# A change to a kernel

A Trainium2 kernel in raw Bass. Each change is traced through the code before it is run; then its result is given, and at the end why.

## The inputs

From the reference program:

~~~python
D_MODEL = 1024
BATCH = 1
SEQ = 1024
DEPTH = 1
HEAD_DIM = 64
POOL_WINDOWS = (2, 4, 8, 16)
POOL_GROUP_DIM = D_MODEL // 16
POOL_DIM = len(POOL_WINDOWS) * POOL_GROUP_DIM
ATTN_GROUPS = ((128, 1), (512, 4), (2048, 16))
N_ATTN_HEADS = (D_MODEL - POOL_DIM) // HEAD_DIM
HEADS_PER_GROUP = N_ATTN_HEADS // len(ATTN_GROUPS)
ATTN_DIM = N_ATTN_HEADS * HEAD_DIM
D_MIX = POOL_DIM + ATTN_DIM
D_IN = POOL_DIM + 3 * ATTN_DIM
D_FF = 64 * int(math.ceil(8 * D_MODEL / (3 * 64)))
RMS_EPS = 1e-6
kernel_name = "hymba_pool_dilated_alibi_macaron"
_drawn_inputs = setup_inputs
def setup_inputs(seed: int = 0) -> dict:
    key = jax.random.key(seed)
    ks = jax.random.split(key, 20)
    f32 = jnp.float32
    def nrm(k, shape, fan_in):
        return jax.random.normal(k, shape, f32) * (fan_in ** -0.5)
    def gain(k, n):
        return 1.0 + 0.02 * jax.random.normal(k, (DEPTH, n), f32)
    return {
        "x": jax.random.normal(ks[0], (BATCH, SEQ, D_MODEL), f32),
        "g_ffn1_pre": gain(ks[1], D_MODEL),
        "w1_gate": nrm(ks[2], (DEPTH, D_MODEL, D_FF), D_MODEL),
        "w1_up": nrm(ks[3], (DEPTH, D_MODEL, D_FF), D_MODEL),
        "w1_down": nrm(ks[4], (DEPTH, D_FF, D_MODEL), D_FF),
        "g_ffn1_post": gain(ks[5], D_MODEL),
        "g_mix_pre": gain(ks[6], D_MODEL),
        "w_in": nrm(ks[7], (DEPTH, D_MODEL, D_IN), D_MODEL),
        "w_pool_lin": nrm(ks[8], (DEPTH, len(POOL_WINDOWS), POOL_GROUP_DIM, POOL_GROUP_DIM), POOL_GROUP_DIM),
        "pool_scale": gain(ks[9], POOL_DIM),
        "w_out": nrm(ks[10], (DEPTH, D_MIX, D_MODEL), D_MIX),
        "g_mix_post": gain(ks[11], D_MODEL),
        "g_ffn2_pre": gain(ks[12], D_MODEL),
        "w2_gate": nrm(ks[13], (DEPTH, D_MODEL, D_FF), D_MODEL),
        "w2_up": nrm(ks[14], (DEPTH, D_MODEL, D_FF), D_MODEL),
        "w2_down": nrm(ks[15], (DEPTH, D_FF, D_MODEL), D_FF),
        "g_ffn2_post": gain(ks[16], D_MODEL),
    }
def setup_inputs(seed=0):
    import zlib
    import numpy as np
    out = dict(_drawn_inputs(seed))
    spreads = {}
    factors = {'g_ffn1_pre': 3.802,
     'g_ffn1_post': 5.631,
     'g_mix_pre': 3.698,
     'pool_scale': 12.003,
     'g_mix_post': 11.96,
     'g_ffn2_pre': 20.5,
     'g_ffn2_post': 36.563}
    for name, (base, spread) in spreads.items():
        noise = np.random.default_rng([zlib.crc32(name.encode()), seed]).standard_normal(out[name].shape)
        drawn = base * np.exp(spread * noise) if base else spread * noise
        out[name] = __import__('jax').numpy.asarray(drawn.astype(out[name].dtype))
    for name, factor in factors.items():
        out[name] = (out[name] * factor).astype(out[name].dtype)
    return out
~~~

## The kernel

This version passes the check below. Parts that the changes do not touch are left out, as marked.

~~~python
from contextlib import ExitStack
import numpy as np
import concourse.bass as bass
from concourse import mybir
F32 = mybir.dt.float32
F32R = mybir.dt.float32r
ALU = mybir.AluOpType
ACT = mybir.ActivationFunctionType
AX = mybir.AxisListType
P = 128
SEQ, D = 1024, 1024
HALF = SEQ // 2
HT = HALF // P
NT = SEQ // P
DT = D // P
FF = 64 * -(-8 * D // (3 * 64))
HEAD = 64
NGROUP, HPG = 3, 4
# ... lines 19 to 26 left out
NTILES = NGROUP * NT
PAD = max(POOL_WINDOWS) // 2
# ... lines 29 to 31 left out
GP, PAIRS, PROD, HALF_D = 10, 11, 7, DT // 2
# ... lines 33 to 35 left out
X_T, Y_T, Z_T = range(3)
# ... lines 37 to 40 left out
G_STEPS, D_STEPS = M_STEPS + 6, PAIRS * PROD
# ... lines 42 to 60 left out
TURN1_BANK, TURN2_BANK = (6, 0, 2, 4), (2, 0, 2, 6)
# ... lines 62 to 65 left out
T_DOWN = [(B22,), (B21, "+", B22), (B21, "-", B11), (B12, "-", B22), (B21,), (B11,), (B12,)]
# ... lines 67 to 79 left out
RING, ST = 6, 6
RAW_SLOTS = 4
IN_UNITS = (POOL_DIM + 3 * N_HEADS * HEAD) // P
OUT_UNITS = DT
OUT_TILES = [(0, 1), (2, 3, 4), (5, 6, 7)]
# ... lines 85 to 87 left out
IN_U0, OUT_U0, STEPS_ALL = [_starts[2], _starts[3]], _starts[4], _starts[-1]
D_SLOT = (1, 2, 0)
_groups = [2 + 6 * a + 2 * g + e for g in range(NGROUP) for a in range(3) for e in range(2)]
# ... lines 91 to 98 stand in the diff
SCHEDULE = {
    (6, "mid"): [("step", 0)],
    (7, "mid"): [("step", 1)], (7, "end"): [("step", 2)],
    (8, "end"): [("v", b) for b in range(0, 4)],
# ... lines 103 to 105 left out
    (11, "mid"): [("step", 6)], (11, "end"): [("step", 7)],
    (12, "end"): [("step", 8)],
    (13, "mid"): [("step", 9)], (13, "end"): [("step", 10)],
    (14, "mid"): [("v", 8)], (14, "end"): [("v", 9)],
# ... lines 110 to 131 stand in the diff
def natural(ap, g, c):
    if g == 0:
        return ap[:, c * HALF:(c + 1) * HALF]
    d = DILATION[g]
    n = d // 2
    return ap.rearrange("p (l r) -> p r l", r=d)[:, c * n:(c + 1) * n, :]
def as_permuted(ap, g):
    if g == 0:
        return ap
    return ap.rearrange("p (r l) -> p r l", r=DILATION[g] // 2)
def own_half(dst, src, g, c):
    if g == 0:
        return dst[:, c * HALF:(c + 1) * HALF], src
    d = DILATION[g]
    n = HALF // d
    return (dst.rearrange("p (r l) -> p r l", r=d)[:, :, c * n:(c + 1) * n], src.rearrange("p (l r) -> p r l", r=d))
def layer_program(nc, io, out, xs1, xs2):
    hd = nc.dram_tensor("hd_dram", (PROD, PAIRS, P, HALF), F32).ap()
    ctx = ExitStack()
    with ctx:
        def sb(name, shape, dt=F32):
            return ctx.enter_context(nc.sbuf_tensor(name, shape, dt))
        def over(kb, name, shape, dt=F32):
            with ExitStack() as st:
                if kb:
                    st.enter_context(nc.sbuf_tensor("in_front_of_" + name, [P, 256 * kb], F32))
                return st.enter_context(nc.sbuf_tensor(name, shape, dt))
        def sem(name):
            return ctx.enter_context(nc.semaphore(name))
        ident = sb("ident", [P, P])
        distance = sb("distance", [P, 3 * 2 * P + P])
        edge = sb("edge", [P, 2, 2 * PAD])
        pool_scale = sb("pool_scale", [P, 2])
# ... lines 165 to 172 stand in the diff
        den_sum = sb("den_sum", [P, NT * HPG])
        raw = sb("raw", [P, RAW_SLOTS, D])
        x_buf = over(0, "x_buf", [P, 2, D])
        probs = over(0, "probs", [P, 2, HPG, 2 * P])
# ... lines 177 to 179 left out
        with ExitStack() as st:
            st.enter_context(nc.sbuf_tensor("in_front_of_wins", [P, 4 * D], F32))
            wins = [st.enter_context(nc.sbuf_tensor(f"win{n}", [P, PAD + SEQ], F32)) for n in (0, 1)]
# ... lines 183 to 187 left out
        g_pre_r = over(76, "g_pre_r", [P, D])
# ... lines 189 to 216 left out
        u_pad = over(136, "u_pad", [P, 2, PAD + SEQ])
        with ExitStack() as st:
            st.enter_context(nc.sbuf_tensor("in_front_of_probsT", [P, 136 * 256 + 2 * (PAD + SEQ)], F32))
            probsT = st.enter_context(nc.sbuf_tensor("probsT", [P, 2, 2, HPG * P], F32))
# ... lines 221 to 227 stand in the diff
        junk_ps = ps[:, 6:8, :].rearrange("p a b -> p (a b)")
        u_loaded = [sem(f"u_loaded{n}") for n in range(2)]
# ... lines 230 to 252 left out
        s3_done = sem("s3_done")
# ... lines 254 to 286 left out
        xlo_done = sem("xlo_done")
# ... lines 288 to 290 left out
        tr_dve = sem("tr_dve")
        q_zeroed = sem("q_zeroed")
        s_done = sem("s_done")
        biased = sem("biased")
        smax_done = sem("smax_done")
        exp_done = sem("exp_done")
# ... lines 297 to 299 left out
        pv_done = sem("pv_done")
        o_done = sem("o_done")
# ... lines 302 to 377 left out
        def x_split(q, part):
            i = q % NT
            cols = bass.ds(i % HT * P, P)
            if Q_MIX <= q < Q_FFN[1]:
                return [xe[i // HT][:, part, 4 * b:4 * b + 4, cols] for b in (0, 1)]
            ops = (OP_A11, OP_A12) if i < HT else (OP_A21, OP_A22)
            return [xg[:, o, part, :, cols] for o in ops]
        def x_turned(bank, b):
            return ps[:, bank + b, :].rearrange("p (a c) -> p a c", a=HALF_D)
        def x_stored(eng, r):
            eng.wait_ge(x_out[r % 2], 16 * (r // 2 + 1))
        def tr_copied(eng, b):
            on_act = TR_ON_ACT[b]
            eng.wait_ge(tr_act if on_act else tr_dve, sum(1 for a in TR_ON_ACT[:b + 1] if a == on_act))
        def copy_v(copy, v):
            b = V_NO[v]
            bank = ps[:, TR_BANK[b], :]
            if 4 <= v < 8:
                c = v - 4
                n = 2 if c < 3 else 1
                copy(b, v_mid[:, 2 * c:2 * c + n, :].rearrange("p a b -> p (a b)"), bank[:, 0:n * HPG * HEAD])
            else:
# ... lines 400 to 410 stand in the diff
        def scale_out(eng, g, w):
            n = HPG // 2
            o = o_all[:, g * NT:(g + 1) * NT, w * P:(w + 1) * P].rearrange("p t (h e) -> p t h e", e=HEAD)
# ... lines 414 to 417 left out
        def _(sp):
            def load_tail(p, t):
                if p:
                    sp.wait_ge(lo_done, G0[1] + t - RAW_SLOTS + 1)
                dst = raw[:, t, :].rearrange("p (a f) -> p a f", a=DT)
                for c, name in enumerate((("gate",), ("up",), ("gate", "up"))[t]):
                    w = io[f"w{p + 1}_{name}"].rearrange("(a p) f -> p a f", p=P)
                    if t == Z_T:
                        sp.dma_start(dst[:, :, c * TAIL:(c + 1) * TAIL], w[:, :, TAIL0 + P:FF]).then_inc(tail_in[t], 16)
                    else:
                        sp.dma_start(dst, w[:, :, TAIL0:TAIL0 + P]).then_inc(tail_in[t], 16)
# ... lines 429 to 537 left out
        def _(act):
# ... lines 539 to 571 left out
            def hi_proj(u):
                k = u - IN_U0[0]
                act.wait_ge(p_loaded[k % RAW_SLOTS], 16 * (k // RAW_SLOTS + 1))
                if u < OUT_U0 + 2:
                    act.wait_ge(used, D0[0] + D_STEPS - 2 + k if k < 2 else u - 1)
                elif u == OUT_U0 + 2:
                    act.wait_ge(pool_step, POOL_STEPS)
                    act.wait_ge(s_done, NTILES)
                else:
                    act.wait_ge(used, u - 2)
                act.activation(big(out_slot(u), 0), raw[:, k % RAW_SLOTS, :], ACT.Copy)\
                   .then_inc(hi_done if u < OUT_U0 else w_hi_done, 1)
# ... lines 584 to 790 left out
            def project_in(hf):
                u0 = IN_U0[hf]
                for l in range(IN_UNITS):
# ... lines 794 to 800 left out
                    if hf == 0 and t < HT:
                        if k == 0:
                            if t == 0:
                                act.wait_ge(xlo_done, Q_MIX + HT)
# ... lines 805 to 817 left out
                    if col < 2:
# ... lines 819 to 822 left out
                        dst = u_pad[:, col, PAD + hf * HALF:PAD + (hf + 1) * HALF]
                    else:
# ... lines 825 to 829 left out
                        dst = (q_all, k_all, vT)[a][:, 2 * g + e, :]
                        dst, src = own_half(dst, src, g, hf)
                    act.activation(dst, src, ACT.Copy, scale=scale).then_inc(z_evac, 1)
                    if hf == 1:
                        items(SCHEDULE.get((l, "end"), []))
            def tr_copy(b, dst, src):
                act.wait_ge(tr_done, b + 1)
                act.activation(dst, src, ACT.Copy).then_inc(tr_act, 1)
            def exps(n):
                act.wait_ge(smax_done, n + 1)
# ... lines 840 to 847 stand in the diff
                    if what == "step":
                        if 0 <= n - 2 < 2 * NT:
                            act.wait_ge(pT_done, n - 1)
                            act.activation(probsT[:, n % 2, 0, :], ps[:, 4, :], ACT.Copy).then_inc(pT_act, 1)
                        if n < NTILES:
# ... lines 853 to 859 stand in the diff
                        act.wait_ge(tr_done, b + 1)
                        act.activation(mixT[:, tt, c * HALF:(c + 1) * HALF], ps[:, TR_BANK[b], :], ACT.Copy,
                                       scale=pool_scale[:, tt:tt + 1]).then_inc(tr_act, 1)
                    elif what == "v" and TR_ON_ACT[V_NO[n]]:
                        copy_v(tr_copy, n)
                    elif what == "stat" and TR_ON_ACT[n]:
                        copy_stat(tr_copy, n)
            def copy_turned(l):
                for c, b in enumerate(TURNED_IN[l]):
# ... lines 869 to 887 stand in the diff
                    for b in POOL_NO[2 * n:2 * n + 2] if n < 2 else TURNED_IN[n]:
                        tr_copied(act, b)
                act.wait_ge(used, OUT_U0 + n - 2)
                x = mixT[:, n % OUT_UNITS, tiles[0] * P:(tiles[-1] + 1) * P]
                act.activation(hs_out[0][:, n % 3, 0:x.shape[-1]], x, ACT.Copy).then_inc(hi_done, 1)
            def out_hi(n):
                hi_proj(OUT_U0 + n)
                out_x_hi(n)
            def evac_mix(part):
                for b, i in enumerate(OUT_TILES[part]):
                    if b < len(OUT_TILES[part]) - 1:
                        act.wait_ge(mix_fin, sum(len(t) - 1 for t in OUT_TILES[:part]) + b + 1)
                    else:
                        act.wait_ge(used, OUT_U0 + OUT_UNITS * (part + 1))
                    act.activation(y_tile(i)[:, 0:HALF], ps[:, 2 * b, :], ACT.Copy).then_inc(mix_act, 1)
            def project_out():
                x_load(R_MIX)
                x_load(R_MIX + 1)
# ... lines 906 to 917 stand in the diff
                        if n == OUT_SQ2[i]:
                            x_store(R_MIX + i)
                            x_load(R_MIX + i + 2)
                            sq2(Q_FFN[1] + i, junk_f[:, :])
# ... lines 922 to 939 left out
            act.dma_start(g_pre_r[:, :], io["g_ffn1_pre"].to_broadcast([P, D])).then_inc(g0_in, 16)
            act.dma_start(ident[:, :], io["ident"]).then_inc(ident_in, 16)
# ... lines 942 to 970 left out
        def _(dve):
# ... lines 972 to 1011 left out
            def x_norm(q, g_pre):
                i = q % NT
                dst = xn_tile(q // Q_FFN[1], i)
                dve.wait_ge(r2_done, q + 1)
                if q >= NT and not (q >= Q_FFN[1] and i >= 6):
                    x_stored(dve, q - NT)
                dve.scalar_tensor_tensor(out=dst, in0=y_tile(i), scalar=r2[:, i:i + 1], in1=g_pre[:, :], op0=ALU.mult,
                                         op1=ALU.mult).then_inc(xn_done, 1)
            def x_lo(q, bank, copied=False):
                dve.wait_ge(xhi_done, q + 1)
                if copied:
                    dve.wait_ge(xcopy_done, HT * (q // Q_FFN[1]) + q % NT + 1)
                hi = x_split(q, 0)
# ... lines 1025 to 1042 stand in the diff
                dve.tensor_tensor(s_sum(OP_S4, i), s_sum(OP_S4, i), s_sum(OP_S2, i), ALU.subtract).then_inc(s14_done, 1)
            def s_lo(p, o):
                for i in range(HT):
                    dve.wait_ge(shi_done, N_S * p + S_NO[o, i])
                    cols = slice(i * P, (i + 1) * P)
                    dve.tensor_tensor(xg[:, o, 1, :, cols], s_sum(o, i).rearrange("p (a c) -> p a c", a=HALF_D),
                                      xg[:, o, 0, :, cols].bitcast(F32), ALU.subtract).then_inc(slo_done, 1)
# ... lines 1050 to 1093 left out
                    dve.wait_ge(up_in, 16 * (2 * p + half + 1))
                    h, up = tail_operand(3 - 2 * half)[0:TAIL, :], up_rows(half)[0:TAIL, :]
                dve.tensor_tensor(h, up, h, ALU.mult).then_inc(tail_done, 1)
# ... lines 1097 to 1104 stand in the diff
                tail_times_up(p, Z_T, 0)
                split(p, 2)
                lo_g(p, 4)
                split(p, 3)
# ... lines 1109 to 1256 left out
            def tr_copy(b, dst, src):
                dve.wait_ge(tr_done, b + 1)
                dve.tensor_copy(dst, src).then_inc(tr_dve, 1)
            def maxima(n):
                g, T = divmod(n, NT)
                nk = P if g == 2 else 2 * P
                d0 = {0: 0 if T == 0 else 2 if T == NT - 1 else 1, 1: T % 2 * 2, 2: 3}[g] * 2 * P
                dve.wait_ge(s_done, n + 1)
                for h in range(HPG):
                    a = dve.scalar_tensor_tensor(out=probs[:, n % 2, h, 0:nk], in0=distance[:, d0:d0 + nk],
                                                 scalar=-SLOPES[g * HPG + h] * DILATION[g],
                                                 in1=ps[:, s_banks(n) + h % 2, h // 2 * 256:h // 2 * 256 + nk],
# ... lines 1269 to 1275 stand in the diff
                dve.tensor_copy(o_all[:, n, :], ps[:, 6, 0:HPG * HEAD]).then_inc(o_done, 1)
            def items(todo):
                for what, n in todo:
                    if what == "step":
                        if 0 <= n - 2 < NTILES:
                            dve.wait_ge(pT_done, n - 1)
                            c = 1 if n - 2 < 2 * NT else 0
# ... lines 1283 to 1295 stand in the diff
                    elif what == "v" and not TR_ON_ACT[V_NO[n]]:
                        copy_v(tr_copy, n)
                    elif what == "stat" and not TR_ON_ACT[n]:
                        copy_stat(tr_copy, n)
            def copy_turned(l):
                for c, b in enumerate(TURNED_IN[l]):
                    if not TR_ON_ACT[b]:
                        copy_o(tr_copy, l, c)
            steps = [0]
            def step(ins):
                steps[0] += 1
                ins.then_inc(stat_step, 1)
            def all_steps():
                dve.wait_ge(stat_step, steps[0])
            def each(ap):
                return ap.rearrange("p (o n) -> p o n", o=1).to_broadcast([P, NGROUP, NT * HPG])
# ... lines 1312 to 1325 stand in the diff
            def last_stats():
                stats_back(1)
                all_steps()
                step(dve.tensor_tensor(m_all[:, :], m_all[:, :], nat[:, 0, 2, :], ALU.min))
# ... lines 1330 to 1332 left out
            def joint_softmax():
# ... lines 1334 to 1341 left out
                step(dve.reciprocal(m_all[:, :], den_sum[:, :]))
                all_steps()
                dve.tensor_tensor(nat[:, 0, :, :], nat[:, 0, :, :], each(m_all[:, :]), ALU.mult).then_inc(coef_done, 1)
                dve.wait_ge(coef_done, 1)
# ... lines 1346 to 1366 stand in the diff
            def out_x_lo(n):
                tiles = OUT_TILES[n // OUT_UNITS]
                x = mixT[:, n % OUT_UNITS, tiles[0] * P:(tiles[-1] + 1) * P]
                c = x.shape[-1]
                dve.wait_ge(hi_done, OUT_U0 + n + 1)
                dve.tensor_tensor(hs_out[1][:, n % 3, 0:c], x, hs_out[0][:, n % 3, 0:c].bitcast(F32), ALU.subtract)\
                   .then_inc(lo_done, 1)
            def out_lo(n):
                out_w_lo(n)
                out_x_lo(n)
            def evac_mix(part):
                for b, i in enumerate(OUT_TILES[part]):
                    if b < len(OUT_TILES[part]) - 1:
                        dve.wait_ge(mix_fin, sum(len(t) - 1 for t in OUT_TILES[:part]) + b + 1)
                    else:
                        dve.wait_ge(used, OUT_U0 + OUT_UNITS * (part + 1))
                    dve.tensor_copy(y_tile(i)[:, HALF:D], ps[:, 2 * b + 1, :]).then_inc(mix_dve, 1)
            def project_out():
                dve.wait_ge(g_in, 64)
# ... lines 1386 to 1405 stand in the diff
                scale_y(R_MIX + 6, g_post_r)
                x_new(R_MIX + 6)
# ... lines 1408 to 1456 left out
        def _(pool):
# ... lines 1458 to 1465 left out
            def scale_of_y(r):
                pool.wait_ge(sq1_done, r + 1)
                rstd(ss1, ms1, r1, r % NT, ms1_done, r, not R_MIX <= r < R_FFN[1]).then_inc(r1_done, 1)
            def scale_x(q):
                pool.wait_ge(sq2_done, q + 1)
                rstd(ss2, ms2, r2, q % NT, ms2_done, q, False).then_inc(r2_done, 1)
# ... lines 1472 to 1560 left out
            def pooling():
                n = [0]
                def step(ins):
                    n[0] += 1
                    ins.then_inc(pool_step, 1)
                    pool.wait_ge(pool_step, n[0])
# ... lines 1567 to 1569 left out
                for tt in range(2):
                    src, dst = u_pad[:, tt, :], wins[0][:, :]
                    for lvl in range(2 * tt + 2):
# ... lines 1573 to 1584 left out
                        src, dst = dst, wins[(lvl + 1) % 2][:, :]
                assert n[0] == POOL_STEPS
            def zero_rows():
                pool.wait_ge(z_evac, IN_UNITS + 2 + 6 * 2 + 2)
                both = q_all[0:HEAD, 4:6, :]
                pool.memset(q_even[HEAD:P, :, :], 0.0).then_inc(q_zeroed, 1)
                pool.tensor_copy(q_even[0:HEAD, :, :], both).then_inc(q_zeroed, 1)
                pool.wait_ge(q_zeroed, 2)
                pool.memset(both, 0.0).then_inc(q_zeroed, 1)
            def pool_weights():
# ... lines 1595 to 1597 left out
                for n in range(len(POOL_WINDOWS)):
                    a = (n % 2) * HEAD
                    pool.dma_start(sel_w[a:a + HEAD, n // 2, a:a + HEAD], io["w_pool_lin"][n]).then_inc(w_pool_in, 16)
# ... lines 1601 to 1611 left out
            pool.wait_ge(pv_done, NTILES)
            gains(g_post_r, "g_mix_post", g_pre_r, "g_ffn2_pre")
            pool.wait_ge(scaled, 2)
            tr_copied(pool, TR_COEF)
            for g in (1, 2):
# ... lines 1617 to 1625 stand in the diff
                scale_x(Q_FFN[1] + i)
            gate_up(1)
            down(1)
# ... lines 1629 to 1641 left out
        def _(pe):
            def turn_x(q, bank):
                pe.wait_ge(xn_done, q + 1)
                i = q % NT
                if q < Q_MIX + HT:
                    if q >= Q_MIX and i >= 2:
                        pe.wait_ge(xlo_done, q - 1)
                elif q != Q_FFN[1]:
                    pe.wait_ge(xlo_done, q)
                src = y_tile(q % NT)
                for a in range(DT):
                    mm = pe.transpose(ps[:, bank + a // 4, a % 4 * P:(a % 4 + 1) * P], src[:, a * P:(a + 1) * P],
                                      ident[:, :])
                mm.then_inc(xT_done, 1)
# ... lines 1656 to 1658 left out
            def turn_second(p, i):
# ... lines 1660 to 1664 left out
                elif i == 2:
                    pe.wait_ge(xlo_done, q - 1)
                elif p == 0:
                    pe.wait_ge(xlo_done, 3 - i)
# ... lines 1669 to 1677 left out
            def tail_product(p, t, half):
# ... lines 1679 to 1687 left out
                if s < 2:
                    if p == 0:
                        pe.wait_ge(xcopy_done, 1)
                    else:
                        pe.wait_ge(xlo_done, Q_FFN[1] + HT)
# ... lines 1693 to 1698 left out
                hi, lo = (tail_w[t][:, part, :].rearrange("p (a f) -> p a f", a=DT) for part in (0, 1))
                if s == 0:
# ... lines 1701 to 1707 left out
                    pe.wait_ge(xlo_done, Q_FFN[p] + HT)
                    for a in range(DT):
                        x_lo = xg[:, (OP_A11, OP_A12)[a // HALF_D], 1, a % HALF_D, :]
                        mm = pe.matmul(acc, hi[:, a, :], x_lo, start=False, stop=(a == DT - 1))
                    mm.then_inc(used, 1)
                    return
                for a in range(DT):
                    o = ((OP_A11, OP_A12), (OP_A21, OP_A22))[half][a // HALF_D]
                    x_hi, x_lo = xg[:, o, 0, a % HALF_D, :], xg[:, o, 1, a % HALF_D, :]
                    pe.matmul(acc, hi[:, a, :], x_hi, start=(a == 0), stop=False)
                    pe.matmul(acc, hi[:, a, :], x_lo, start=False, stop=False)
                    mm = pe.matmul(acc, lo[:, a, :], x_hi, start=False, stop=(a == DT - 1))
                mm.then_inc(used, 1)
            def product(p, m):
# ... lines 1722 to 1726 left out
                if n < 2:
                    if (n, k) == (0, 0):
                        if p == 0:
                            pe.wait_ge(xcopy_done, HT)
                        else:
# ... lines 1732 to 1738 stand in the diff
                        pe.wait_ge(tail_done, 4 * p + 4)
                elif k == 0:
# ... lines 1741 to 1750 left out
                hi, lo = small(slot, 0), small(slot, 1)
                acc = ps[:, bank, :]
                more = k in (4, 6)
                for a in range(HALF_D):
                    x_hi, x_lo = xg[:, o, 0, a, :], xg[:, o, 1, a, :]
                    pe.matmul(acc, hi[:, a, :], x_hi, start=(a == 0 and not more), stop=False, skip_group_check=more)
                    pe.matmul(acc, hi[:, a, :], x_lo, start=False, stop=False, skip_group_check=more)
                    mm = pe.matmul(acc, lo[:, a, :], x_hi, start=False, stop=(a == HALF_D - 1), skip_group_check=more)
                mm.then_inc(used, 1)
# ... lines 1760 to 1827 left out
            def weights_by_x(u, half, bank, mid=()):
# ... lines 1829 to 1831 left out
                for a in range(DT):
                    if a == DT // 2:
                        items(mid)
                    x_hi, x_lo = xe[half][:, 0, a, :], xe[half][:, 1, a, :]
                    pe.matmul(ps[:, bank, :], hi[:, a, :], x_hi, start=(a == 0), stop=False)
                    pe.matmul(ps[:, bank, :], hi[:, a, :], x_lo, start=False, stop=False)
                    mm = pe.matmul(ps[:, bank, :], lo[:, a, :], x_hi, start=False, stop=(a == DT - 1))
                mm.then_inc(used, 1)
            def project_in():
                pe.wait_ge(xlo_done, Q_MIX + HT)
# ... lines 1842 to 1847 left out
            def project_in_and_attend():
                pe.wait_ge(xlo_done, Q_MIX + NT)
# ... lines 1850 to 1859 left out
            def turn_v(v):
# ... lines 1861 to 1865 left out
                    g, c, off, last = (v - 4) // 4, v % 4, 0, 8 + 6 * ((v - 4) // 4)
                pe.wait_ge(z_evac, IN_UNITS + last)
# ... lines 1868 to 1874 stand in the diff
                    for w in range(2):
                        k0 = (2 * c + e) * P + off
                        mm = pe.transpose(ps[:, bank, (2 * e + w) * P:(2 * e + w + 1) * P],
                                          vT[:, 2 * g + w, k0:k0 + P], ident[:, :])
                mm.then_inc(tr_done, 1)
            def window(n):
                g, T = divmod(n, NT)
# ... lines 1882 to 1891 left out
            def scores(n):
                g, T = divmod(n, NT)
                k0, vs = window(n)
                nk = len(vs) * P
# ... lines 1896 to 1898 left out
                wait(pe, smax_done, n if n <= 19 else n - 1)
                if g == 2:
                    pe.wait_ge(q_zeroed, 3)
                for h in range(HPG):
# ... lines 1903 to 1907 left out
                    mm = pe.matmul(ps[:, s_banks(n) + h % 2, h // 2 * 256:h // 2 * 256 + nk], q[:, T * P:(T + 1) * P],
                                   k_all[r, 2 * g + h // 2, k0:k0 + nk], start=True, stop=True)
                mm.then_inc(s_done, 1)
            def turn(n):
                vs = window(n)[1]
                pe.wait_ge(exp_done, n + 1)
# ... lines 1914 to 1919 left out
                for c in range(len(vs)):
                    for h in range(HPG):
                        mm = pe.transpose(ps[:, 4 + c, h * P:(h + 1) * P], probs[:, n % 2, h, c * P:(c + 1) * P],
                                          ident[:, :])
                mm.then_inc(pT_done, 1)
            def values(n):
# ... lines 1926 to 1932 left out
                if n >= 1:
                    pe.wait_ge(o_done, n)
                for h in range(HPG):
                    for c, v in enumerate(vs):
                        o = h * HEAD
                        mm = pe.matmul(ps[:, 6, o:o + HEAD], probsT[:, n % 2, c, h * P:(h + 1) * P],
# ... lines 1939 to 1950 stand in the diff
                    if what == "v":
                        turn_v(n)
                    elif what == "stat":
                        turn_stat(n)
                    elif what == "pool":
                        pool_linear(n)
                    elif what == "nat":
                        turn_back(n)
                    elif what == "unit":
                        out_unit(n)
                    elif what == "step":
                        if 0 <= n - 2 < NTILES:
                            turn(n - 2)
                        if SCORES_FIRST <= n < NTILES:
                            scores(n)
                        if 0 <= n - 3 < NTILES:
                            values(n - 3)
                        if n < SCORES_FIRST:
                            scores(n)
            def pool_linear(t):
                pe.wait_ge(pool_step, POOL_STEPS)
                pe.wait_ge(w_pool_in, 16 * len(POOL_WINDOWS))
                tt, c, b = t // 2, t % 2, POOL_NO[t]
                bank = tr_bank(b)
                pe.matmul(ps[:, bank, :], sel_w[:, tt, :], u_pad[:, tt, PAD + c * HALF:PAD + (c + 1) * HALF],
# ... lines 1976 to 1997 stand in the diff
                        mm = pe.transpose(ps[0:HPG, bank, j * P:(j + 1) * P], nat[:, 0, g, n:n + HPG], ident[:, :])
                    mm.then_inc(tr_done, 1)
            def turn_coefficients_back():
                for b in range(TR_ROWS, TR_ROWS + 4):
                    tr_copied(pe, b)
                bank = tr_bank(TR_COEF)
# ... lines 2004 to 2010 stand in the diff
                g, w = (l - 2) // 2, l % 2
                pe.wait_ge(scaled, l - 1)
                for c, b in enumerate(TURNED_IN[l]):
                    bank = tr_bank(b)
                    for T in range(4):
                        mm = pe.transpose(ps[:, bank, T * P:(T + 1) * P],
                                          o_all[:, g * NT + 4 * c + T, w * P:(w + 1) * P], ident[:, :])
                    mm.then_inc(tr_done, 1)
            def out_unit(n):
                part, l = n // OUT_UNITS, n % OUT_UNITS
# ... lines 2021 to 2027 stand in the diff
                        pe.wait_ge(mix_dve, i + 1)
                    hi, lo = (h[:, b, m * P:(m + 1) * P] for h in hs_out)
                    for c in (0, 1):
                        acc, cols = ps[:, 2 * m + c, :], slice(c * HALF, (c + 1) * HALF)
                        pe.matmul(acc, hi, big(b, 0)[:, cols], start=(l == 0), stop=False)
                        pe.matmul(acc, hi, big(b, 1)[:, cols], start=False, stop=False)
                        mm = pe.matmul(acc, lo, big(b, 0)[:, cols], start=False, stop=(l == OUT_UNITS - 1))
                    if l == OUT_UNITS - 1 and m < len(tiles) - 1:
                        mm.then_inc(mix_fin, 1)
                mm.then_inc(used, 1)
            def project_out():
                pe.wait_ge(pT_act, 2 * NT)
# ... lines 2040 to 2048 stand in the diff
                    out_unit(n)
                    if 2 <= n < OUT_UNITS - 2:
# ... lines 2051 to 2055 left out
            pe.wait_ge(xlo_done, 1)
# ... lines 2057 to 2081 left out
def kernel(**inputs):
# ... lines 2083 to 2096 left out
    xs1 = nc.dram_tensor("xs1_dram", (SEQ, D), F32).ap()
    xs2 = nc.dram_tensor("xs2_dram", (SEQ, D), F32).ap()
# ... lines 2099 to 2101 left out
~~~

## The check

Each version is built for the chip and then run in the instruction-level simulator with its race detector on. The run must end, and the outputs must be finite and agree with the reference within bounds. A version can fail by a data race, a semaphore race, a deadlock, NaN or inf, wrong values, a read of memory that it has not written, or a refusal by the build. The simulator fills memory that was never written with NaN and refuses most reads of bytes that still belong to an earlier tile. The race detector takes semaphore waits and drains, with what follows from them, as order. Queue order serves between TensorE's matmuls and transposes, except in the row-tile case below; on another engine it does not order a compute instruction's write after an earlier compute instruction's read, whatever the distance. It also counts as data races, when nothing orders them, two engines on one PSUM bank and 32-partition quadrant, reads included; two matmuls from different row tiles of one tiling mode into one bank and quadrant; and two Pool instructions in which different Q7 cores both read or both write the same 16 partitions, the cores being counted from each operand's start partition. A wait on an engine's compute instruction covers its earlier compute instructions. Most reads of SBUF or PSUM bytes last written under another tensor's name are refused, padding included.

## Change 1, to the kernel above

~~~diff
--- before.py
+++ after.py
@@ -91,8 +91,8 @@
 IN_COLS = [_groups + [0, 1], [0, 1] + _groups]
 Q_FFN, Q_MIX = (0, 16), 8
 R_FFN, R_MIX = (0, 16), 8
-OUT_SQ1, OUT_NEW, OUT_SQ2 = (7, 9, 16, 17, 19), (8, 10, 17, 18, 20), (9, 11, 18, 19, 21)
-OUT_NORM, OUT_TURN = (10, 12, 19, 20, 22), (12, 15, 21, 22)
+OUT_SQ1, OUT_NEW, OUT_SQ2 = (7, 8, 16, 17, 19), (8, 9, 17, 18, 21), (9, 10, 18, 19, 22)
+OUT_NORM, OUT_TURN = (10, 11, 19, 20), (12, 14, 20, 22)
 EARLY = len(OUT_SQ1)
 FILL, FILL_BANK = (6, 0, 8, 3, 14), (5, 5, 5, 5, 6)
 STEPS = NTILES + 3
@@ -110,22 +110,21 @@
     (15, "mid"): [("v", 10)], (15, "end"): [("v", 11)],
     (16, "mid"): [("step", 11)], (16, "end"): [("step", 12)],
     (17, "mid"): [("step", 13)], (17, "end"): [("step", 14)],
-    (18, "mid"): [("step", 15)], (18, "end"): [("stat", 12), ("step", 16)],
-    (19, "mid"): [("outw", 0), ("stat", 13), ("step", 17)], (19, "end"): [("stat", 14), ("step", 18)],
+    (18, "mid"): [("step", 15)], (18, "end"): [("step", 16)],
+    (19, "mid"): [("outw", 0), ("stat", 12), ("step", 17)], (19, "end"): [("stat", 13), ("step", 18)],
 }
-AFTER_IN = [("stat", 15), ("v", 12), ("step", 19), ("v", 13), ("pool", 0), ("step", 20), ("v", 14), ("pool", 1),
-            ("step", 21), ("v", 15), ("pool", 2), ("pool", 3), ("step", 22), ("stat", 24), ("stat", 25), ("step", 23),
-            ("nat", 0), ("step", 24), ("stat", 27), ("stat", 28), ("step", 25), ("outx", 0), ("nat", 1), ("step", 26),
-            ("unit", 0)]
+AFTER_IN = [("outw", 1), ("nat", 0), ("v", 12), ("step", 19), ("v", 13), ("pool", 0), ("step", 20), ("v", 14), ("pool", 1),
+            ("step", 21), ("xh", 0), ("v", 15), ("pool", 2), ("step", 22), ("xl", 0), ("pool", 3), ("stat", 23),
+            ("step", 23), ("unit", 0), ("stat", 24), ("xh", 1), ("step", 24), ("nat", 1), ("step", 25), ("step", 26)]
 SCORES_FIRST = 19
+LAST_VALUES = 2
 OUT_EARLY = OUT_UNITS - 1
-V_NO, POOL_NO = (*range(12), 16, 17, 19, 21), (18, 20, 22, 23)
-STAT_NO = {12: (1, 0, 0), 13: (1, 0, 1), 14: (1, 1, 0), 15: (1, 1, 1), 24: (2, 0, 0), 25: (2, 1, 0), 27: (2, 0, 1), 28: (2, 1, 1)}
-TR_NAT, TR_ROWS, TR_COEF, TR_END = (26, 29), 30, 36, 47
-TURNED_IN = {2: (34, 35), 3: (37, 38), 4: (39, 40), 5: (41, 42), 6: (43, 44), 7: (45, 46)}
-TR_BANK = [4 + b % 4 for b in range(8)] + [7] * 9 + [5, 7, 5, 7, 5, 7, 5, 7, 5, 7, 5, 7, 5] + [6, 7, 4, 5] + [6, 7, 4]\
-    + [5, 6, 7, 4, 5, 6, 7, 4, 5, 6]
-TR_ON_DVE = (1, 3, 5, 7, 9, 11, 16, 21, 26, 28, 29, 35, 36, 38, 42, 46)
+V_NO, POOL_NO = (*range(12), 15, 16, 18, 20), (17, 19, 21, 22)
+STAT_NO = {12: (1, 0), 13: (1, 1), 23: (2, 0), 24: (2, 1)}
+TR_NAT, TR_ROWS, TR_COEF, TR_END = (14, 25), 26, 32, 43
+TURNED_IN = {2: (30, 31), 3: (33, 34), 4: (35, 36), 5: (37, 38), 6: (39, 40), 7: (41, 42)}
+TR_BANK = [4 + b % 4 for b in range(8)] + [7] * 7 + [5, 7] * 5 + [5] + [7, 4, 5, 6] + [7, 4, 5] + [6, 7, 4, 5] * 2 + [6, 7]
+TR_ON_DVE = (1, 3, 5, 7, 9, 11, 14, 15, 20, 25, 31, 32, 34, 36, 38, 40, 42)
 TR_ON_ACT = [b not in TR_ON_DVE for b in range(TR_END)]
 def s_banks(n):
     return 0 if n >= 19 and n % 2 else 2
@@ -165,8 +164,7 @@
         neg_half = sb("neg_half", [P, 1])
         ss1, ms1, r1, ss2, ms2, r2 = (sb(n, [P, NT]) for n in ("ss1", "ms1", "r1", "ss2", "ms2", "r2"))
         ssa, msa = (sb(n, [P, HT]) for n in ("ssa", "msa"))
-        m_neg = sb("m_neg", [P, NTILES * HPG])
-        den = sb("den", [P, NTILES * HPG])
+        stats = sb("stats", [P, NTILES, 2, HPG])
         coef = sb("coef", [P, NTILES * HPG])
         nat = sb("nat", [P, 2, NGROUP, NT * HPG])
         m_all = sb("m_all", [P, NT * HPG])
@@ -221,7 +219,7 @@
         mixT = over(32, "mixT", [P, DT, SEQ])
         junk_f = over(80, "junk_f", [P, D])
         hs_out = [over(84, "mhi", [P, 3, 3 * P], F32R), over(89, "mlo", [P, 3, 3 * P], F32R)]
-        rows_ = [over(96, "rows1", [HPG, 2, SEQ]), over(0, "rows2", [HPG, 2, SEQ])]
+        rows_ = [over(96, "rows1", [2 * HPG, SEQ]), over(0, "rows2", [2 * HPG, SEQ])]
         sb("region_big", [P, 136 * 256 + 2 * (PAD + SEQ) + 2 * SEQ])
         o_all = vT[:, :, :].rearrange("p t (n e) -> p (t n) e", e=HPG * HEAD)
         ps = ctx.enter_context(nc.psum_tensor("ps", [P, 8, 512], F32))
@@ -400,11 +398,11 @@
                 g, c = (0, v) if v < 4 else ((v - 4) // 4, v % 4)
                 copy(b, v_nat[:, g, 2 * c:2 * c + 2, :].rearrange("p a b -> p (a b)"), bank)
         def copy_stat(copy, b):
-            g, s, c = STAT_NO[b]
-            copy(b, natural(rows_[g - 1][:, s, :], g, c), as_permuted(ps[0:HPG, TR_BANK[b], :], g))
+            g, c = STAT_NO[b]
+            copy(b, natural(rows_[g - 1][:, :], g, c), as_permuted(ps[0:2 * HPG, TR_BANK[b], :], g))
         def copy_coef_rows(copy, b):
             g, c = 1 + (b - TR_ROWS) // 2, (b - TR_ROWS) % 2
-            copy(b, *own_half(rows_[g - 1][:, 0, :], ps[0:HPG, TR_BANK[b], :], g, c))
+            copy(b, *own_half(rows_[g - 1][0:HPG, :], ps[0:HPG, TR_BANK[b], :], g, c))
         def copy_o(copy, l, c):
             g, w, b = (l - 2) // 2, l % 2, TURNED_IN[l][c]
             copy(b, natural(mixT[:, 2 + 2 * g + w, :], g, c), as_permuted(ps[:, TR_BANK[b], :], g))
@@ -840,8 +838,7 @@
                 nk = P if n >= 2 * NT else 2 * P
                 for h in range(HPG):
                     a = act.activation(probs[:, n % 2, h, 0:nk], probs[:, n % 2, h, 0:nk], ACT.Exp,
-                                       bias=m_neg[:, n * HPG + h:n * HPG + h + 1],
-                                       accum_out=den[:, n * HPG + h:n * HPG + h + 1])
+                                       bias=stats[:, n, 0, h:h + 1], accum_out=stats[:, n, 1, h:h + 1])
                 a.then_inc(exp_done, 1)
             def items(todo):
                 for what, n in todo:
@@ -853,7 +850,7 @@
                             exps(n)
                     elif what == "outw":
                         hi_proj(OUT_U0 + n)
-                    elif what == "outx":
+                    elif what == "xh":
                         out_x_hi(n)
                     elif what == "pool":
                         tt, c, b = n // 2, n % 2, POOL_NO[n]
@@ -869,19 +866,22 @@
                     if TR_ON_ACT[b]:
                         copy_o(tr_copy, l, c)
             def joint_softmax():
-                out_hi(1)
                 act.wait_ge(stat_step, STAT_EXP)
                 e = nat[:, 0, :, :].rearrange("p g n -> p (g n)")
                 act.activation(e, e, ACT.Exp).then_inc(stat_exp, 1)
+                for n in range(NTILES - LAST_VALUES, NTILES):
+                    act.wait_ge(pv_done, n + 1)
+                    act.activation(o_all[:, n, :], ps[:, 6, 0:HPG * HEAD], ACT.Copy).then_inc(o_done, 1)
                 hi_proj(OUT_U0 + 2)
                 for b in range(TR_ROWS, TR_ROWS + 4):
                     copy_coef_rows(tr_copy, b)
                 copy_turned(2)
                 out_x_hi(2)
-                copy_turned(3)
-                for l in range(4, OUT_UNITS):
-                    out_hi(l - 1)
+                for l in range(3, OUT_UNITS):
+                    hi_proj(OUT_U0 + l)
                     copy_turned(l)
+                    if l < OUT_UNITS - 1:
+                        out_x_hi(l)
             def out_x_hi(n):
                 tiles = OUT_TILES[n // OUT_UNITS]
                 if n < OUT_UNITS:
@@ -906,12 +906,14 @@
                 for n in range(3 * OUT_UNITS - 1):
                     if n % OUT_UNITS == OUT_UNITS - 1:
                         evac_mix(n // OUT_UNITS)
+                    if n + 2 == OUT_EARLY:
+                        out_x_hi(n + 2)
+                    elif OUT_EARLY < n + 2 < 3 * OUT_UNITS:
+                        out_hi(n + 2)
                     for i in range(HT):
                         if n == OUT_TURN[i]:
                             x_hi(Q_FFN[1] + i, 6)
                             x_copy(Q_FFN[1] + i, 6)
-                    if OUT_EARLY <= n + 2 < 3 * OUT_UNITS:
-                        out_hi(n + 2)
                     for i in range(EARLY):
                         if n == OUT_SQ1[i]:
                             sq1(R_MIX + i, junk_f[:, :], mixed)
@@ -1025,18 +1027,24 @@
                 for b, dst in enumerate(x_split(q, 1)):
                     a = dve.tensor_tensor(dst, x_turned(bank, b), hi[b].bitcast(F32), ALU.subtract)
                 a.then_inc(xlo_done, 1)
-            def split(p, i):
+            def split_first(p, i):
                 q, bank = Q_FFN[p] + HT + i, TURN2_BANK[i]
                 dve.wait_ge(xhi_done, q + 1)
                 dve.wait_ge(xcopy_done, HT * p + i + 1)
-                hi = x_split(q, 0)
-                for b, dst in enumerate(x_split(q, 1)):
-                    dve.tensor_tensor(dst, x_turned(bank, b), hi[b].bitcast(F32), ALU.subtract)
+                x_second_lo(q, bank, 0)
                 if p and i >= 2:
                     x_stored(dve, R_MIX + HT + i)
                 dve.tensor_tensor(s_sum(OP_S3, i), y0[:, i, 0:HALF], ps[:, bank, :], ALU.subtract).then_inc(s3_done, 1)
+            def split_rest(p, i):
+                q, bank = Q_FFN[p] + HT + i, TURN2_BANK[i]
+                x_second_lo(q, bank, 1)
                 dve.wait_ge(s3_done, HT * p + i + 1)
                 dve.tensor_tensor(s_sum(OP_S2, i), ps[:, bank + 1, :], s_sum(OP_S3, i), ALU.subtract).then_inc(xlo_done, 1)
+            def x_second_lo(q, bank, b):
+                dve.tensor_tensor(x_split(q, 1)[b], x_turned(bank, b), x_split(q, 0)[b].bitcast(F32), ALU.subtract)
+            def split(p, i):
+                split_first(p, i)
+                split_rest(p, i)
             def s_14(p, i):
                 dve.wait_ge(xlo_done, Q_FFN[p] + HT + i + 1)
                 dve.tensor_tensor(s_sum(OP_S1, i), s_sum(OP_S2, i), s_sum(OP_S1, i), ALU.add).then_inc(s14_done, 1)
@@ -1097,8 +1105,9 @@
             def first_steps(p):
                 lo_g(p, 0)
                 split(p, 0)
-                split(p, 1)
+                split_first(p, 1)
                 lo_g(p, 1)
+                split_rest(p, 1)
                 lo_g(p, 2)
                 tail_times_up(p, Y_T, 0)
                 lo_g(p, 3)
@@ -1269,7 +1278,7 @@
                                                  op0=ALU.mult, op1=ALU.add)
                 a.then_inc(biased, 1)
                 dve.wait_ge(biased, n + 1)
-                dve.tensor_reduce(m_neg[:, n * HPG:(n + 1) * HPG], probs[:, n % 2, :, 0:nk], AX.X, ALU.max,
+                dve.tensor_reduce(stats[:, n, 0, :], probs[:, n % 2, :, 0:nk], AX.X, ALU.max,
                                   negate=True).then_inc(smax_done, 1)
             def copy_values(n):
                 dve.wait_ge(pv_done, n + 1)
@@ -1283,13 +1292,13 @@
                             dve.tensor_copy(probsT[:, n % 2, c, :], ps[:, 4 + c, :]).then_inc(pT_dve, 1)
                         if SCORES_FIRST <= n < NTILES:
                             maxima(n)
-                        if 0 <= n - 3 < NTILES:
+                        if 0 <= n - 3 < NTILES - LAST_VALUES:
                             copy_values(n - 3)
                         if n < SCORES_FIRST:
                             maxima(n)
                     elif what == "outw":
                         out_w_lo(n)
-                    elif what == "outx":
+                    elif what == "xl":
                         out_x_lo(n)
                     elif what == "nat":
                         (first_stats, last_stats)[n]()
@@ -1312,14 +1321,15 @@
             def stats_back(k):
                 b = TR_NAT[k]
                 dve.wait_ge(tr_done, b + 1)
-                back = ps[:, TR_BANK[b], 0:2 * NT * HPG].rearrange("p (s n) -> p s n", s=2)
-                step(dve.tensor_copy(nat[:, 0, k + 1, :], back[:, 0, :]))
-                dve.tensor_copy(nat[:, 1, k + 1, :], back[:, 1, :]).then_inc(tr_dve, 1)
+                back = ps[:, TR_BANK[b], 0:2 * NT * HPG].rearrange("p (j s h) -> p s j h", s=2, h=HPG)
+                for s in (0, 1):
+                    a = dve.tensor_copy(nat[:, s, k + 1, :].rearrange("p (j h) -> p j h", h=HPG), back[:, s, :, :])
+                    step(a) if s == 0 else a.then_inc(tr_dve, 1)
             def first_stats():
                 dve.wait_ge(smax_done, NT)
-                step(dve.tensor_copy(nat[:, 0, 0, :], m_neg[:, 0:NT * HPG]))
                 dve.wait_ge(exp_done, NT)
-                step(dve.tensor_copy(nat[:, 1, 0, :], den[:, 0:NT * HPG]))
+                for s in (0, 1):
+                    step(dve.tensor_copy(nat[:, s, 0, :].rearrange("p (j h) -> p j h", h=HPG), stats[:, 0:NT, s, :]))
                 stats_back(0)
                 all_steps()
                 step(dve.tensor_tensor(m_all[:, :], nat[:, 0, 0, :], nat[:, 0, 1, :], ALU.min))
@@ -1346,21 +1356,17 @@
                 dve.tensor_copy(coef[:, 0:NT * HPG], nat[:, 0, 0, :]).then_inc(coef_done, 1)
                 dve.wait_ge(coef_done, 2)
                 scale_out(dve, 0, 0).then_inc(scaled, 1)
+                out_x_lo(1)
                 scale_out(dve, 0, 1).then_inc(scaled, 1)
-                out_lo(1)
                 out_w_lo(2)
                 copy_turned(2)
+                out_x_lo(2)
                 tr_copy(TR_COEF, coef[:, NT * HPG:], ps[:, TR_BANK[TR_COEF], 0:2 * NT * HPG])
-                out_x_lo(2)
-                copy_turned(3)
-                out_lo(3)
-                copy_turned(4)
-                out_lo(4)
-                copy_turned(5)
-                out_lo(5)
-                copy_turned(6)
-                out_lo(6)
-                copy_turned(7)
+                for l in range(3, OUT_UNITS):
+                    out_w_lo(l)
+                    copy_turned(l)
+                    if l < OUT_UNITS - 1:
+                        out_x_lo(l)
             def out_w_lo(n):
                 dve.wait_ge(w_hi_done, n + 1)
                 w_lo(OUT_U0 + n)
@@ -1386,20 +1392,23 @@
                 for n in range(3 * OUT_UNITS - 1):
                     if n % OUT_UNITS == OUT_UNITS - 1:
                         evac_mix(n // OUT_UNITS)
-                    if OUT_EARLY <= n + 2 < 3 * OUT_UNITS:
+                    if n + 2 == OUT_EARLY:
+                        out_x_lo(n + 2)
+                    elif OUT_EARLY < n + 2 < 3 * OUT_UNITS:
                         out_lo(n + 2)
-                    for i in range(HT):
-                        if n == OUT_TURN[i]:
-                            x_lo(Q_FFN[1] + i, 6, copied=True)
                     for i in range(EARLY):
                         if n == OUT_NEW[i]:
                             scale_y(R_MIX + i, g_post_r)
                             x_new(R_MIX + i)
-                        if n == OUT_NORM[i]:
+                        if i < HT and n == OUT_NORM[i]:
                             x_norm(Q_FFN[1] + i, g_pre_r)
+                    for i in range(HT):
+                        if n == OUT_TURN[i]:
+                            x_lo(Q_FFN[1] + i, 6, copied=True)
                 lo_tail(1, X_T)
             def last_mixed():
                 lo_tail(1, Y_T)
+                x_norm(Q_FFN[1] + EARLY - 1, g_pre_r)
                 evac_mix(2)
                 scale_y(R_MIX + 5, g_post_r)
                 x_new(R_MIX + 5)
@@ -1617,9 +1626,11 @@
                 for w in (0, 1):
                     scale_out(pool, g, w).then_inc(scaled, 1)
             pool.wait_ge(g_in, 64)
-            for i in range(EARLY):
-                scale_of_y(R_MIX + i)
-                scale_x(Q_FFN[1] + i)
+            for tiles in ((0, 1), (2, 3), (4,)):
+                for i in tiles:
+                    scale_of_y(R_MIX + i)
+                for i in tiles:
+                    scale_x(Q_FFN[1] + i)
             for i in range(EARLY, NT):
                 scale_of_y(R_MIX + i)
             for i in range(EARLY, NT):
@@ -1732,7 +1743,7 @@
                             pe.wait_ge(mix_act, NT)
                             pe.wait_ge(mix_dve, NT)
                     if (n, k) == (1, 0):
-                        pe.wait_ge(xlo_done, Q_FFN[p] + HT + 2)
+                        pe.wait_ge(s3_done, HT * p + 2)
                     if (n, k) == (0, 1):
                         pe.wait_ge(tail_act, 6 * p + 6)
                     if (n, k) == (1, 1):
@@ -1868,7 +1879,7 @@
                 if v < 2:
                     pe.wait_ge(pT_dve, 1)
                     pe.wait_ge(pT_act, 1)
-                if v == 13:
+                if v == 12:
                     pe.wait_ge(pT_dve, 2 * NT)
                 bank = tr_bank(V_NO[v])
                 for e in range(1 if v == 7 else 2):
@@ -1939,12 +1950,13 @@
                                        v[:, h * HEAD:(h + 1) * HEAD], start=(c == 0), stop=(c == len(vs) - 1))
                 mm.then_inc(pv_done, 1)
             def turn_stat(b):
-                g, s, c = STAT_NO[b]
-                pe.wait_ge((smax_done, exp_done)[s], g * NT + 4 * (c + 1))
+                g, c = STAT_NO[b]
+                pe.wait_ge(exp_done, g * NT + 4 * (c + 1))
                 bank = tr_bank(b)
                 for T in range(4):
-                    n = (g * NT + 4 * c + T) * HPG
-                    mm = pe.transpose(ps[0:HPG, bank, T * P:(T + 1) * P], (m_neg, den)[s][:, n:n + HPG], ident[:, :])
+                    n = g * NT + 4 * c + T
+                    mm = pe.transpose(ps[0:2 * HPG, bank, T * P:(T + 1) * P],
+                                      stats[:, n, :, :].rearrange("p s h -> p (s h)"), ident[:, :])
                 mm.then_inc(tr_done, 1)
             def items(todo):
                 for what, n in todo:
@@ -1976,22 +1988,21 @@
                           start=True, stop=True).then_inc(tr_done, 1)
             def turn_back(k):
                 b = TR_NAT[k]
-                for a, (g, _, _) in STAT_NO.items():
+                for a, (g, _) in STAT_NO.items():
                     if g == k + 1:
                         tr_copied(pe, a)
                 bank = tr_bank(b)
-                for s in range(2):
-                    for j in range(NT):
-                        n = (s * NT + j) * HPG
-                        mm = pe.transpose(ps[:, bank, n:n + HPG], rows_[k][:, s, j * P:(j + 1) * P],
-                                          ident[0:HPG, 0:HPG])
+                for j in range(NT):
+                    n = j * 2 * HPG
+                    mm = pe.transpose(ps[:, bank, n:n + 2 * HPG], rows_[k][:, j * P:(j + 1) * P],
+                                      ident[0:2 * HPG, 0:2 * HPG])
                 mm.then_inc(tr_done, 1)
             def turn_coefficient_rows():
                 pe.wait_ge(coef_done, 1)
                 for b in range(TR_ROWS, TR_ROWS + 4):
                     g, c = 1 + (b - TR_ROWS) // 2, (b - TR_ROWS) % 2
                     bank = tr_bank(b)
-                    if b == TR_ROWS:
+                    if TR_BANK[b] == 6:
                         pe.wait_ge(o_done, NTILES)
                     for j in range(4):
                         n = (4 * c + j) * HPG
@@ -2004,7 +2015,7 @@
                 for g in range(2):
                     for T in range(NT):
                         n = (g * NT + T) * HPG
-                        mm = pe.transpose(ps[:, bank, n:n + HPG], rows_[g][:, 0, T * P:(T + 1) * P],
+                        mm = pe.transpose(ps[:, bank, n:n + HPG], rows_[g][0:HPG, T * P:(T + 1) * P],
                                           ident[0:HPG, 0:HPG])
                 mm.then_inc(tr_done, 1)
             def turn_outputs(l):
@@ -2021,7 +2032,9 @@
                 u, tiles = OUT_U0 + n, OUT_TILES[part]
                 pe.wait_ge(lo_done, u + 1)
                 b = out_slot(u)
-                for m in range(len(tiles)):
+                for m in (1, 0) if n == 0 else range(len(tiles)):
+                    if n == 0:
+                        pe.wait_ge(smax_done, NTILES - m)
                     if l == 0 and part and m < len(OUT_TILES[part - 1]):
                         i = OUT_TILES[part - 1][m]
                         pe.wait_ge(mix_act, i + 1)
@@ -2040,9 +2053,10 @@
                 pe.wait_ge(pT_dve, NTILES)
                 turn_coefficient_rows()
                 turn_outputs(2)
+                out_unit(1)
                 turn_coefficients_back()
                 turn_outputs(3)
-                for n in range(1, 3 * OUT_UNITS):
+                for n in range(2, 3 * OUT_UNITS):
                     for i in range(HT):
                         if n == OUT_TURN[i]:
                             turn_x(Q_FFN[1] + i, 6)
~~~

### Trace

1. Hunks in diff order.
   - OUT_SQ1, OUT_NEW, OUT_SQ2, OUT_NORM and OUT_TURN: new times for the mixer tail. OUT_NORM has four entries.
   - SCHEDULE, AFTER_IN, V_NO, POOL_NO, STAT_NO, TR_*: transpose renumbering, banks 4 to 7, tr_act and tr_dve split. LAST_VALUES=2.
   - `stats` replaces m_neg and den; rows_ becomes [8,1024].
   - copy_stat, copy_coef_rows, exps, maxima, stats_back, turn_stat, turn_back: the new layout.
   - ACT joint_softmax copies values 22 and 23 (bank 6, o_done). Units are reordered on ACT, DVE and PE.
   - split becomes split_first and split_rest; PE product (1,0) waits on s3_done.
   - Pool groups its scale calls. `v == 12` takes the bank 5 wait. out_unit(0) runs m as (1,0) with smax_done waits. The fifth x_norm moves to last_mixed.

2. Numbering: does PE increment tr_done in index order? v0 to v11 give 0..11, and stat 12 and 13 come in item 19. Then nat0=14, v12=15, v13=16, pool0=17, v14=18, pool1=19, v15=20, pool2=21, pool3=22, stat 23, stat 24, nat1=25. Rows are 26..29, outputs(2) 30,31, COEF 32, outputs(3..7) 33..42. All agree with V_NO, POOL_NO and TR_NAT. TR_BANK has 8+7+10+1+4+3+8+2 = 43 entries, equal to TR_END. DVE runs 1,3,5,7,9,11,14,15,20,25,31,32,34,36,38,40,42 in that order, and ACT runs the rest in order, so the tr_copied counts hold.

3. Banks. Index 15 (v12) is the first in bank 5 after the probsT transposes. The last c=1 turn is n=15 at step 17, and `if v == 12: pe.wait_ge(pT_dve, 2 * NT)` gives 16 copies. nat0 before it is in bank 7. The body of tr_bank is left out. Index 27 in bank 4 follows `pe.wait_ge(pT_dve, NTILES)`. Index 29 is the only row index in bank 6, and `TR_BANK[b] == 6` waits for o_done 24. The bank list and its guard match.

4. Statistics layout. A transpose of stats[:, n] is 128x8 into ps[0:8, bank, 128 columns]. turn_stat waits on exp_done only; exps(n) itself waits `smax_done, n + 1`, so the maxima are ordered too. stat 12 needs exp_done 12 after step 16; stat 13 needs 16 after step 17; stat 23 needs 20 after step 22; stat 24 needs 24 after step 23. Each is reachable. natural() for g=1 writes r 0..1 and then 2..3, and for g=2 r 0..7 and then 8..15, so all 1024 columns of the 8 rows are written before turn_back. turn_back puts j*8+s*4+h, and "(j s h)" reads that back. The pieces are [P,8,4] on both sides. stat_step gains two plus one in first_stats as before, so STAT_EXP stays valid.

5. Does rows2 at offset 0 hit probs slot 0? stat 23 writes the first 4 KiB that the earlier stat 24 wrote, after the same step 22, with values that the earlier turn_back needed intact. The lines placing other tensors are left out; the column bytes are not new, only partitions 4..7 are. Nothing printed makes this a fault.

6. Values on two engines. DVE copies 0..21 (`NTILES - LAST_VALUES`). PE values(22) at step 25 waits o_done 22. ACT waits pv_done 23, copies, o_done 23; values(23) waits 23; ACT waits pv_done 24, o_done 24. The increments cannot swap engines, because pv_done 23 follows o_done 22. Does ACT reach this? It first waits for STAT_EXP, which DVE reaches in nat1, before step 25 (pT_done 24, from PE turn(23) ahead of values(22)) and an empty step 26. PE stuck at values(23) owes DVE nothing there, so the cycle does not form. Pool reads o_all 22 and 23 after TR_COEF, which follows PE waiting for ACT's row copies, issued after these copies. That closes the cross-engine read.

7. Unit 0 between steps 23 and 24. The last score banks are 2,3 for n=22 and 0,1 for n=23. m=1 waits smax_done 23 and writes 2,3; m=0 waits 24 and writes 0,1. No scores follow. Its input needs lo_done OUT_U0+1: `("xl", 0)` after step 22, from `("xh", 0)` on ACT after pool 1 (indices 17,19). hi_proj(OUT_U0+1) waits used OUT_U0, so all projection units are done before its slot and hs_out are written. What else lies under hs_out is left out.

8. Output loop. PE: rows, outputs(2), unit 1, coefficients back, outputs(3). DVE: scale (0,0), x_lo(1), scale (0,1), w_lo(2), copy 31, x_lo(2), COEF. unit 1 needs x_lo(1), whose xh 1 ran in AFTER_IN. x_lo(2) needs ACT copy 30 and DVE copy 31, both transposed before unit 1. For l=3, hi_proj waits used OUT_U0+1. For l=7 it waits OUT_U0+5, and copy_turned(7) needs outputs(7) after unit 5. x_hi(7) and x_lo(7) come at n=5 in project_out. hs_out slot 3%3=0 is reused after used OUT_U0+1. No circular wait appears.

9. Mixer tail. Tile 0: sq1 at 7, new 8, sq2 9, norm 10, turn 12. Tile 1: 8, 9, 10, 11, 14. Pool takes y(0), y(1), x(0), x(1): y(1) needs sq1 at 8, before norm 0 at 10. Tiles 2,3: 16/17, 17/18, 18/19, 19/20, turns 20/22. At n=20 PE turns before unit 20; xn_done 19 comes at DVE n=19, whose out_lo(21) needs used OUT_U0+19 only. DVE does the norm before x_lo at 20, matching what PE needs at 22. Tile 4: sq1 19, new 21, sq2 and store 22, norm in last_mixed after those. x_load for tile 4 is issued at 18. These waits resolve.

10. split: could product (1,0) write a bank still read? split_first(1) reads bank TURN2_BANK[1]=0 twice, and s3_done covers both; split_rest still reads bank 1. The bank of product (1,0) is chosen in left-out lines. If it is 0, the shorter wait suffices; if 1, it races. Product (1,1) waits `tail_done, 4 * p + 4`; the printed `tail_times_up(p, Y_T, 0)` and `tail_times_up(p, Z_T, 0)` follow split_rest(1), but which call is the fourth increment is not printed. The operand of (1,0) is also unseen; (0,0) runs with no wait on the second tiles. split_rest waits s3_done before S2, so its read-after-write is covered.

11. Weighing: no deadlock, layout or count fault was found. The riskiest new accesses are ACT's copies of bank 6, closed by the pv_done and o_done alternation, and product (1,0) behind `s3_done`, which rests on the unprinted bank. A PSUM conflict there would be the first failure if one exists. The forecast is a pass.

Verdict before the run: it passes the check (chance of passing: 75 in 100).

### Result

The version passed the check. It also gave the right result on a Trainium2 chip.

## Why change 1 passed

A near version failed with a data race:

~~~text
PsumBankConflict: PSUM bank conflict (core 0): DVE READ(ps) and the earlier PE WRITE(ps) both use PSUM bank 0, partitions 0-31, and nothing orders them: the earlier instruction is PE instruction #4352 and engine DVE is only synchronized with PE instructions through #4345.
Prior Instruction I-13926 :  PE Matmult out=[dt.float32@ps_set:[[4096, 128], [1, 512]]] in=[dt.float32r@ring_set:[[6144, 128], [1, 512]], dt.float32r@mlo_set:[[1152, 128], [1, 128]]] start_tensor_calc=False stop_tensor_calc=False tile_size=(128, 128) tile_position=(0, 0) 
[cut]
~~~

From that version to this one:

~~~diff
--- before.py
+++ after.py
@@ -2033,5 +2033,7 @@
                 pe.wait_ge(lo_done, u + 1)
                 b = out_slot(u)
-                for m in range(len(tiles)):
+                for m in (1, 0) if n == 0 else range(len(tiles)):
+                    if n == 0:
+                        pe.wait_ge(smax_done, NTILES - m)
                     if l == 0 and part and m < len(OUT_TILES[part - 1]):
                         i = OUT_TILES[part - 1][m]
~~~

The tightest place is `("unit", 0)`, which follows `("step", 23)` in `AFTER_IN`. In step 23, PE issues `scores(23)` into banks 0 and 1, since `s_banks(23)` is 0. DVE's `maxima(23)` reads them there. The scores of n=22 are in banks 2 and 3. Unit 0 writes banks `2 * m + c`: 0 and 1 for m=0, 2 and 3 for m=1.

`pe.wait_ge(smax_done, NTILES - m)` makes m=1 wait for 23 and m=0 for 24, so each bank pair has been read before it is overwritten. The order (1, 0) takes the pair that frees first. The waits can be met: `maxima(23)` needs pT_done 22 from `turn(21)` and s_done 24 from `scores(23)`. PE issues both in step 23, before unit 0.

The near version ran m=0 first without these waits. Its message names a PE matmul with an `mlo_set` operand writing bank 0 and an unordered DVE read of bank 0. The reader is `maxima(23)`: the only wait that differs is on `smax_done`, which `maxima` increments, and `scores(23)` already waits for smax_done 22, so the earlier maxima that read bank 0 are finished. Queue order on PE cannot order DVE's read.

The deciding rule is in the message, and the Trainium skill's PSUM page agrees: a TensorE write and a VectorE access to one bank and quadrant must not overlap.

The trace in hindsight. The forecast was right. Step 7 decided it: it assigned banks 2,3 to n=22 and 0,1 to n=23, and matched them to smax_done 23 and 24. The near run confirms that need, although the last step ranked bank 6 and product (1,0) as riskier.

Step 10 rested on left-out lines for the bank and operand of product (1,0) and for the order of `tail_done`; step 5 on the unprinted placement of `rows2` against `probs`; step 3 on `tr_bank`; step 7 on what lies under `hs_out`. The pass closes these for the simulator's check, and the chip run gave the right result, without showing which lines close them.

To carry over. When a matmul unit is moved forward among score steps, list the PSUM banks it writes, find the last reader of each on another engine, and check that a wait from which that reader's completion follows, such as one on its own semaphore with the count for that step, stands before the write.
